# A change to a kernel

A Trainium2 kernel in raw Bass. Each change is traced through the code before it is run; then its result is given, and at the end why.

## The inputs

From the reference program:

~~~python
D_MODEL = 1024
BATCH = 1
SEQ = 256
DEPTH = 2
CTX_LEN = 256
GRID_W = 64
HEAD_DIM = 64
ROPE_THETA = 10000.0
EPS = 1e-6
NEG_INF = -1e30
D_FF = 2816
N_BRANCH = 4
BRANCH_W = 256
WA_Q_HEADS = 4
WA_KV_HEADS = 2
WA_WINDOW = 128
WA_BLOCK = 128
NA_HEADS = 4
NA_ROWS = 8
NA_COLS = 16
NA_QCOLS = 16
NA_KCOLS = 32
GA_Q_HEADS = 4
GA_KV_HEADS = 2
GA_BLOCK = 128
SSM_HEADS = 4
SSM_HEAD_DIM = 64
SSM_GROUPS = 2
SSM_STATE = 128
SSM_CONV = 5
SSM_CHUNK = 128
SSM_INNER = SSM_HEADS * SSM_HEAD_DIM
SSM_CONV_CH = SSM_INNER + 2 * SSM_GROUPS * SSM_STATE
IN_SIZES = (WA_Q_HEADS * HEAD_DIM, WA_KV_HEADS * HEAD_DIM, WA_KV_HEADS * HEAD_DIM,
            NA_HEADS * HEAD_DIM, NA_HEADS * HEAD_DIM, NA_HEADS * HEAD_DIM,
            GA_Q_HEADS * HEAD_DIM, GA_KV_HEADS * HEAD_DIM, GA_KV_HEADS * HEAD_DIM,
            SSM_INNER, SSM_CONV_CH, 2 * SSM_HEADS,
            N_BRANCH * D_MODEL)
kernel_name = 'hybrid_flow_backbone'
~~~

The reference program's inputs, by name, type and shape:

~~~text
x: float32 [1, 256, 1024]
c: float32 [1, 1024]
ctx: float32 [1, 256, 1024]
c_ctx: float32 [1024]
w_mod: float32 [2, 1024, 9216]
b_mod: float32 [2, 9216]
norm_ffn1: float32 [2, 1024]
ffn1_w_gate: float32 [2, 1024, 2816]
ffn1_w_up: float32 [2, 1024, 2816]
ffn1_w_down: float32 [2, 2816, 1024]
norm_mix: float32 [2, 1024]
w_in: float32 [2, 1024, 6920]
b_gate: float32 [2, 4096]
attn_sink: float32 [2, 4]
na_rpb: float32 [2, 4, 15, 31]
qk_norm_q: float32 [2, 64]
qk_norm_k: float32 [2, 64]
ssm_conv_w: float32 [2, 5, 768]
ssm_conv_b: float32 [2, 768]
ssm_dt_bias: float32 [2, 2, 4]
ssm_a_log: float32 [2, 2, 4]
ssm_d: float32 [2, 4]
ssm_norm: float32 [2, 256]
w_branch: float32 [2, 4, 256, 1024]
w_out: float32 [2, 1024, 1024]
norm_ffn2: float32 [2, 1024]
ffn2_w_gate: float32 [2, 1024, 2816]
ffn2_w_up: float32 [2, 1024, 2816]
ffn2_w_down: float32 [2, 2816, 1024]
final_norm: float32 [1024]
~~~

## The kernel

This version passes the check below. Parts that the changes do not touch are left out, as marked.

~~~python
from contextlib import ExitStack
import math
import numpy as np
import concourse.bass as bass
from concourse import mybir
F32 = mybir.dt.float32
F32R = mybir.dt.float32r
ALU = mybir.AluOpType
ACT = mybir.ActivationFunctionType
AX_X = mybir.AxisListType.X
P = 128
LAYERS = 2
D = 1024
DC = D // P
LAT, CTX = 256, 256
TOK = LAT + CTX
FF = 2816
HD = 64
# ... lines 19 to 46 left out
CONST_COLS = {}
# ... lines 48 to 55 left out
def constants():
    c = np.zeros((P, CONSTS), np.float32)
    def put(name, a):
        lo, hi = CONST_COLS[name]
# ... lines 60 to 87 left out
    pos = np.arange(LAT)
# ... lines 89 to 96 left out
class Signal:
# ... lines 98 to 100 left out
    def done(self, ins, step=None):
# ... lines 102 to 106 left out
    def wait(self, eng, step):
        eng.wait_ge(self.sem, self.values.get((self.name, step), self.by))
class Unit:
    def __init__(self, kind, rows, dmas):
        self.kind, self.rows, self.dmas = kind, rows, dmas
SLOTS = 4
SLOT_ROWS = 8
PARTS = [(0, 8), (8, 6), (14, 8)]
MOD_FIRST = 16
AHEAD = 3
# ... lines 117 to 128 left out
HALVED = [(0, (1, 2)), (0, "out"), (0, (2, 2)), (1, (1, 2))]
# ... lines 130 to 133 left out
def plan_units():
    units, first = [], {}
    def stage(name, n, kind, rows, dmas=1):
        first[name] = len(units)
        units.extend(Unit(kind, rows, dmas) for _ in range(n))
# ... lines 139 to 141 left out
        for ffn in (1, 2):
# ... lines 143 to 156 left out
    for u, unit in enumerate(units):
        unit.slot = u % SLOTS
        count[unit.slot] += 16 * unit.dmas
        unit.loaded = count[unit.slot]
        unit.product = products
        products += unit.kind == "product"
    return units, first
def build(nc, values, x, c, ctx_tokens, c_ctx, w_mod, b_mod, norm_ffn1, ffn1_w_gate, ffn1_w_up, ffn1_w_down,
          norm_mix, w_in, b_gate, attn_sink, na_rpb, qk_norm_q, qk_norm_k, ssm_conv_w, ssm_conv_b, ssm_dt_bias,
          ssm_a_log, ssm_d, ssm_norm, w_branch, w_out, norm_ffn2, ffn2_w_gate, ffn2_w_up, ffn2_w_down, final_norm,
# ... lines 167 to 172 stand in the diff
            return where.enter_context(nc.sbuf_tensor(name, shape, dt))
        def signal(name, by=1):
            return Signal(nc, ctx, name, values, by)
        X = sb("X", [P, DC, TOK])
        h_hi = sb("h_hi", [P, DC, TOK], F32R)
        h_lo = sb("h_lo", [P, DC, TOK], F32R)
        raw = [sb(f"raw{s}", [P, SLOT_ROWS, P]) for s in range(SLOTS)]
        w_hi = [sb(f"w_hi{s}", [P, SLOT_ROWS, P], F32R) for s in range(2)]
        w_lo = [sb(f"w_lo{s}", [P, SLOT_ROWS, P], F32R) for s in range(2)]
# ... lines 182 to 215 left out
        wdt_lo = sb("wdt_lo", [P, DC, 8], F32R)
        with ExitStack() as region:
# ... lines 218 to 223 stand in the diff
                K = sb("K", [P, 14, TOK], F32, mixer)
                v_tok = sb("v_tok", [P, 4, 4 * P], F32, mixer)
                x_tok = sb("x_tok", [P, 4, 2 * P], F32, mixer)
                k_swap = sb("k_swap", [P, 2, TOK], F32, mixer)
            with ExitStack() as merge:
                y_hi = sb("y_hi", [P, 8, TOK], F32R, merge)
# ... lines 230 to 239 left out
        bank = [ctx.enter_context(nc.psum_tensor(f"bank{b}", [P, TOK], F32)) for b in range(8)]
        def const(name):
            lo, hi = CONST_COLS[name]
# ... lines 243 to 245 left out
        loaded = [ctx.enter_context(nc.semaphore(f"loaded{s}")) for s in range(SLOTS)]
        unit_done = ctx.enter_context(nc.semaphore("unit_done"))
        hi_made = ctx.enter_context(nc.semaphore("hi_made"))
        lo_made = ctx.enter_context(nc.semaphore("lo_made"))
        hi_used = ctx.enter_context(nc.semaphore("hi_used"))
# ... lines 251 to 281 left out
        h_made = signal("h_made")
# ... lines 283 to 342 left out
        def gates_at(last_layer, t):
            per = 2 if last_layer else 1
# ... lines 345 to 354 left out
        def gate_bank(idx, n):
            at = (idx % 2) * LAT if n == LAT else 0
# ... lines 357 to 372 left out
        def streams(n):
            return range(n // LAT)
# ... lines 375 to 408 left out
        def stream_cols(st):
            return slice(st * LAT, (st + 1) * LAT)
# ... lines 411 to 418 left out
        for (l, ffn), groups in MAC_PHASES.items():
# ... lines 420 to 427 left out
        def _(sp):
# ... lines 429 to 433 left out
            def load(u, i, per, *sources):
                unit = units[u]
                if u >= SLOTS or not isinstance(i, int):
                    old = units[u - SLOTS + per[0]]
                    if old.kind == "mod":
                        sp.wait_ge(unit_done, u - SLOTS + 1 + i * per[0])
                    else:
                        sp.wait_ge(lo_made, old.product - per[1] + 1 + i * per[1])
                for rows, src in sources:
                    sp.dma_start(raw[unit.slot][:, rows[0]:rows[1], :], src).then_inc(loaded[unit.slot], 16)
# ... lines 444 to 455 left out
            for l in range(LAYERS):
                if l == 0:
                    for j in range(MOD_FIRST):
                        unit = units[first["mod"] + j]
                        if j >= SLOTS:
                            sp.wait_ge(unit_done, j - SLOTS + 1)
                        sp.dma_start(raw[unit.slot][:, :, :].rearrange("p r c -> p (r c)").rearrange("p (k n) -> p k n", k=2),
                                     w_mod[0].rearrange("(k p) n -> p k n", p=P)[:, 2 * (j % 4):2 * (j % 4) + 2, j // 4 * 4 * P:(j // 4 + 1) * 4 * P]
                                     ).then_inc(loaded[unit.slot], 16)
                for ffn in (1, 2):
# ... lines 466 to 480 left out
                    for part, (c0, n) in enumerate(PARTS):
# ... lines 482 to 488 left out
                        for again in range(sweep_halves(l, (ffn, part))):
                            stage(first["down", l, ffn, part] + again * DC, DC, lambda j: [((0, n), columns(wd, l, j * P, n, c0))])
            for t in range(2):
# ... lines 492 to 515 stand in the diff
                with eng.Fori(1, n_turns - 1) as i:
# ... lines 517 to 519 left out
        def at(u0, j, i):
            return (u0 + 4 * i + j, 0, (0, 0)) if isinstance(i, int) else (u0 + j, i, (4, 4))
        @block.tensor
# ... lines 523 to 529 stand in the diff
                        if before:
                            before(k)
                        hi, lo = rhs(k)
                        pe.matmul(psum, w_hi[s][:, row0 + k, :], hi, start=(k == 0), stop=False)
                        mm = pe.matmul(psum, w_hi[s][:, row0 + k, :], lo, start=False, stop=False)
                mm.then_inc(hi_used, 1)
                pe.wait_ge(lo_made, unit.product + 1 + i * per[1])
                for psum, row0, rows, rhs, _ in terms:
                    for k in range(rows):
                        mm = pe.matmul(psum, w_lo[s][:, row0 + k, :], rhs(k)[0], start=False, stop=(k == rows - 1))
# ... lines 540 to 546 stand in the diff
                    mm = pe.matmul(psum, w_hi[s][:, k, :], h_lo[:, k, 0:n], start=False, stop=False)
# ... lines 548 to 554 stand in the diff
                mm.then_inc(unit_done, 1)
# ... lines 556 to 562 stand in the diff
                    merged.wait(pe, (l, d - 1 if d < 7 else 5))
                for k in range(4):
                    psum = branch_bank(d, k)[:, 0:n]
                    for c in range(2):
# ... lines 567 to 569 left out
                        pe.matmul(psum, row, y_hi[:, 2 * k + c, 0:n], start=(c == 0), stop=False)
                        mm = pe.matmul(psum, row, y_lo[:, 2 * k + c, 0:n], start=False, stop=False)
                    if k == 3:
                        mm.then_inc(hi_used, 1)
                    for c in range(2):
                        mm = pe.matmul(psum, w_lo[s][:, 2 * k + c, :], y_hi[:, 2 * k + c, 0:n], start=False, stop=(c == 1))
# ... lines 576 to 608 stand in the diff
                cols = stream_cols(st)
                (summed if key == (0, 1) else pooled).wait(pe, (key, DC - 2, st))
                pe.matmul(sum_bank(key, st)[:, cols], const("ones"), wb[:, 1, cols], start=True, stop=False)
                squares.wait(pe, (key, DC - 1, st))
                mm = pe.matmul(sum_bank(key, st)[:, cols], const("ones"), wa[:, (DC - 1) % 2, cols], start=False, stop=True)
                sums.done(mm, (key, st))
            def modulation(i, j):
                unit = units[first["mod"] + 4 * i + j]
                pe.wait_ge(loaded[unit.slot], unit.loaded)
# ... lines 618 to 620 left out
                for k in (2 * j, 2 * j + 1):
                    rows = slice(32 * (k % 4), 32 * (k % 4) + 32)
                    mm = pe.matmul(row_bank(i)[rows, :], cact[:, k, :], two[:, k % 2, :], start=(k < 4), stop=(k >= 4))
                mm.then_inc(unit_done, 1)
# ... lines 625 to 630 left out
            def sum_macs(u):
                for g in sum_after.get(u, ()):
# ... lines 633 to 635 left out
                    elif l == 0 and chunk0 == 3 * DC:
                        vectors.wait(pe, (0, "gate"))
# ... lines 638 to 648 left out
            def up(l, ffn, part, n):
                u0, c0 = first["up", l, ffn, part], inner_first[l, ffn, part]
                for i in range(PARTS[part][1] // 2):
                    start = 0
# ... lines 653 to 659 stand in the diff
                            read = silu_done if j % 2 == 0 else inner_made
                            pe.wait_ge(read, i * 2 + (c0 + j // 2 - 1))
                        product(*at(u0, j, i), (bank[j][:, 0:n], 0, DC, h_rhs(n), None))
                        sum_macs(u0 + 4 * i + j)
            def between(l, name, d):
                key, n = next_norm(l, name)
                if key and (l, name) in HALVED and d == DC:
                    sum_squares(key, 0)
                if key and (l, name) not in HALVED and d == DC - 1:
                    sum_squares(key, 0)
            def down(l, ffn, part, n):
                u0, a0 = first["down", l, ffn, part], add_first[l, (ffn, part)]
                rows = PARTS[part][1]
                last = inner_first[l, ffn, part] + rows
                for d in range(sweep_steps(l, (ffn, part))):
                    if a0 + d >= 2:
                        pe.wait_ge(added, a0 + d - 1)
                    cols = stream_cols(d // DC) if (l, (ffn, part)) in HALVED else slice(0, n)
                    product(u0 + d, 0, (0, 0), (bank[4 + d % 2][:, cols], 0, rows, lambda k: (inner_hi[:, k, cols], inner_lo[:, k, cols]),
                                                (lambda k: pe.wait_ge(inner_lo_made, last - rows + k + 1)) if d == 0 else None))
# ... lines 680 to 753 left out
            for l in range(LAYERS):
                last_layer = l == LAYERS - 1
# ... lines 756 to 777 left out
                for part in range(len(PARTS)):
                    up(l, 1, part, TOK)
                    down(l, 1, part, TOK)
                u0 = first["in", l]
                for pos, c in enumerate(IN_ORDER):
                    if pos >= 4:
                        projected.wait(pe, (l, IN_ORDER[pos - 4]))
# ... lines 785 to 792 stand in the diff
                tasks = attention_tasks(last_layer)
                n_tasks = len(tasks)
                n = tokens(l, "q")
                def score(t):
                    br, i, st, qt = tasks[t]
                    keys = slice(0, TOK) if st == 0 else slice(LAT, TOK)
                    for hh in range(2):
                        if t >= 1:
                            exped.wait(pe, (l, t - 1, hh))
                        rows = slice(HD * hh, HD * hh + HD)
# ... lines 803 to 811 left out
                def turn(t):
# ... lines 813 to 820 left out
                def mix(job):
                    br, i, st, _ = tasks[2 * job]
# ... lines 823 to 853 left out
                for t in range(mixer_turns(last_layer)):
# ... lines 855 to 858 left out
                    for j, idx in enumerate(gates_at(last_layer, t)):
                        if j == 0 and idx >= 1:
                            gate_open.wait(pe, (l, idx - 1))
# ... lines 862 to 887 left out
                for d in range(sweep_steps(l, "out")):
                    pe.wait_ge(added, a0 + d - 1)
                    cols = stream_cols(d // DC) if (l, "out") in HALVED else slice(0, n)
                    if d == 0:
                        merged.wait(pe, (l, 6))
                    product(u0 + d, 0, (0, 0), (bank[4 + d % 2][:, cols], 0, DC, lambda k: (h_hi[:, k, cols], h_lo[:, k, cols]),
                                                (lambda k: h_made.wait(pe, (l, "merged", k))) if d == 0 else None))
# ... lines 895 to 907 left out
        def _(act):
# ... lines 909 to 917 left out
            def root(key, psum_signal, step, psum, dst, scale):
                psum_signal.wait(act, step)
                roots.done(act.activation(dst, psum, ACT.Sqrt, bias=eps_col[0:psum.shape[0], 0:1], scale=scale), key)
            def norm_root(key, st):
                root((key, st), sums, (key, st), sum_bank(key, st)[:, stream_cols(st)], rstd[:, stream_cols(st)], 1.0 / D)
                if key[0] != "final" and key != (0, 1):
                    vectors.wait(act, (key[0], "rest" if key[1] == 2 or key == (0, "mix") else "in"))
            def norm_hi(key, k, st):
# ... lines 926 to 936 stand in the diff
                def body(i):
                    straight = isinstance(i, int)
# ... lines 939 to 945 stand in the diff
                                act.wait_ge(inner_made, i * 2 + (c - 1))
                            act.activation(wa[:, (j // 2) % 2, 0:n], bank[j][:, 0:n], ACT.Silu).then_inc(silu_done, 1)
                        if j % 2 == 1:
                            act.wait_ge(inner_made, i * 2 + (c + 1))
                            act.activation(inner_hi[:, bass.ds(i * 2 + j // 2, 1), 0:n], wb[:, (j // 2) % 2:(j // 2) % 2 + 1, 0:n],
                                           ACT.Copy).then_inc(inner_hi_made, 1)
# ... lines 952 to 954 left out
            def scale_rows(u):
                for g, h in mac_after.get(u, ()):
                    if 1 not in group_streams(g):
                        continue
                    slot = mac_slot[g, h]
                    wm_loaded[slot].wait(act, (g, h))
# ... lines 961 to 972 left out
            def copy_modulation(i):
                act.wait_ge(unit_done, first["mod"] + 4 * i + 4)
                if i >= 2:
                    act.wait_ge(mod_turned, i - 1)
                act.activation(scores[:, i % 2, :], row_bank(i)[:, :], ACT.Copy).then_inc(mod_copied, 1)
            def block_splits(l, name, u0):
                key, n = next_norm(l, name)
                halved = (l, name) in HALVED
# ... lines 981 to 987 stand in the diff
                        if halved and d == DC:
# ... lines 989 to 1044 left out
            for l in range(LAYERS):
                last_layer = l == LAYERS - 1
                if l == 0:
                    for i in range(MOD_FIRST // 4):
# ... lines 1049 to 1061 left out
                        for k in start_chunks(i):
                            pe_start.wait(act, ("x", k))
                            start_copied.done(act.activation(X[:, k, :], bank[1 + k % 3][:, :], ACT.Copy), ("x", k))
                            start_copied.wait(act, ("x", k))
                            square_start(k)
                    for s in range(2):
                        split_hi(act, s)
                    vectors.wait(act, (0, "in"))
# ... lines 1070 to 1089 stand in the diff
                        i = c - XS
                        if i >= 2:
# ... lines 1092 to 1103 left out
                def open_gate(idx, written, psum):
                    k, d = idx // DC, idx % DC
                    act.wait_ge(unit_done, written + 1)
                    if idx < STORED:
                        if idx >= 2:
                            gates_stored[idx % 2].wait(act, (l, idx - 2))
# ... lines 1110 to 1120 left out
                def copy_turned(t):
                    _, _, st, qt = tasks[t]
# ... lines 1123 to 1158 left out
                def store_y(job):
                    br, i, st, _ = tasks[2 * job]
# ... lines 1161 to 1168 left out
                n0 = units[first["gates", l]].product
                last_source = source_turn(last_layer, 7)
                last_turn = mixer_turns(last_layer) - 1
                for t in range(last_turn + 1):
                    for idx in gates_at(last_layer, t - 1):
                        open_gate(idx, first["gates", l] + gates_at(last_layer, t - 1)[-1], gate_bank(idx, n))
                    if 1 <= t <= n_tasks:
                        copy_turned(t - 1)
# ... lines 1177 to 1183 stand in the diff
                    if t == last_source + 3:
                        for g in range(2):
# ... lines 1186 to 1189 left out
                    if t == n_tasks:
                        root((l, "ssm"), prep_done, (l, "ssm"), bank[5][:, 0:n], rstd[:, 0:n], 1.0 / 256)
# ... lines 1192 to 1198 stand in the diff
                    open_gate(idx, first["gates", l] + EARLY - 1, gate_bank(idx, n))
                def split_merged(k):
                    merged.wait(act, (l, k))
                    if k == 0:
                        act.wait_ge(unit_done, first["gate", l, DC - 1] + 1)
                    h_hi_made.done(act.activation(h_hi[:, k, 0:n], Q[:, k, 0:n], ACT.Copy), (l, "merged", k))
# ... lines 1205 to 1218 stand in the diff
            norm_root(("final", 0), 0)
            for t in range(2):
                for half in range(2):
                    pe_start.wait(act, ("out", t, half))
                    ins = act.activation(out_rows[:, t, half * 512:(half + 1) * 512], bank[2 * t + half][:, :], ACT.Copy)
                    start_copied.done(ins, ("out", t))
        @block.vector
        def _(dve):
# ... lines 1227 to 1242 left out
            def norm_scale(key, k, st):
                if k >= 2:
                    h_hi_made.wait(dve, (*key, k - 2, st))
                    h_made.wait(dve, (*key, k - 2, st))
                normed.done(dve.scalar_tensor_tensor(out=wa[:, k % 2, stream_cols(st)], in0=X[:, k, stream_cols(st)], scalar=gain[:, norm_vectors(key), k, st:st + 1],
                                                     in1=rstd[:, stream_cols(st)], op0=ALU.mult, op1=ALU.mult), (*key, k, st))
            def norm_lo(key, k, st):
                normed.wait(dve, (*key, k, st))
                h_hi_made.wait(dve, (*key, k, st))
# ... lines 1252 to 1265 stand in the diff
                def body(i):
                    straight = isinstance(i, int)
                    for j in range(4):
# ... lines 1269 to 1275 stand in the diff
                            if not (straight and c + 2 * i < 2):
                                dve.wait_ge(inner_lo_made, i * 2 + (c - 1))
                            dve.tensor_tensor(wb[:, b, 0:n], bank[j][:, 0:n], wa[:, b, 0:n], ALU.mult).then_inc(inner_made, 1)
                        if j % 2 == 1:
                            dve.wait_ge(inner_hi_made, i * 2 + (c + 1))
                            at_chunk = bass.ds(i * 2 + j // 2, 1)
                            dve.tensor_tensor(inner_lo[:, at_chunk, 0:n], wb[:, b:b + 1, 0:n],
                                              inner_hi[:, at_chunk, 0:n].bitcast(F32), ALU.subtract).then_inc(inner_lo_made, 1)
# ... lines 1284 to 1288 left out
            def multiply_add(u):
                for g, h in mac_after.get(u, ()):
                    l, chunk0 = MAC_GROUPS[g]
                    slot = mac_slot[g, h]
                    acc = mac_acc[g % 2][:, 0, :]
                    wm_loaded[slot].wait(dve, (g, h))
# ... lines 1295 to 1304 left out
            def add_block(l, name, u0, n, gate_i):
                key, _ = next_norm(l, name)
                halved = (l, name) in HALVED
# ... lines 1308 to 1314 stand in the diff
                    for st in [d // DC] if halved else streams(n):
                        ins = dve.scalar_tensor_tensor(out=X[:, d % DC, stream_cols(st)], in0=bank[4 + d % 2][:, stream_cols(st)],
                                                       scalar=gatev[:, gate_i, d % DC, st:st + 1],
# ... lines 1318 to 1324 stand in the diff
                        norm_scale(key, d - DC, 0)
# ... lines 1326 to 1332 stand in the diff
            def modulation_vectors(l, portion):
# ... lines 1334 to 1341 left out
                halves = group_streams(portion_group(l, portion)) if portion != "in" else range(2)
# ... lines 1343 to 1414 left out
            for l in range(LAYERS):
                for g in range(2):
                    for half in range(2):
                        rows = slice(half * HD, (half + 1) * HD)
# ... lines 1419 to 1421 left out
            for l in range(LAYERS):
                last_layer = l == LAYERS - 1
                nq = tokens(l, "q")
                if l == 0:
# ... lines 1426 to 1431 left out
                    for st in range(2):
                        for k in range(DC + 1):
                            if k < DC:
                                norm_scale((0, 1), k, st)
                            if k >= 1:
# ... lines 1437 to 1448 stand in the diff
                for i in range(2):
                    ins = dve.memset(padded[i][:, :, 0:2], 0.0)
# ... lines 1451 to 1457 stand in the diff
                link(dve.tensor_scalar(sink8[:, :], sink8[:, :], BIG, None, ALU.mult))
                bias_ready.wait(dve, l)
                tasks = attention_tasks(last_layer)
# ... lines 1461 to 1477 left out
                def normalise(t):
                    br, _, st, _ = tasks[t]
# ... lines 1480 to 1521 left out
                def split_y(b):
                    y_hi_made.wait(dve, (l, b))
                    y_made.done(dve.tensor_tensor(y_lo[:, b, 0:nq], chunk(QCHUNKS[b])[:, 0:nq], y_hi[:, b, 0:nq].bitcast(F32), ALU.subtract), (l, b))
                n0 = units[first["gates", l]].product
# ... lines 1526 to 1532 stand in the diff
                    for g in range(2):
                        if t == source_turn(last_layer, 4 * g + 3) + 2:
# ... lines 1535 to 1550 left out
                            split_y(b)
# ... lines 1552 to 1561 stand in the diff
                        gate = (gate_slot(d, k) if k < 3 else last_gate(d))[:, 0:nq]
                        if k < 3:
                            branch_done.wait(dve, (l, d, k))
                        else:
                            dve.wait_ge(unit_done, first["branch", l, d] + 1)
                        to = Q[:, d, 0:nq] if k == 0 else gate
                        merging.done(dve.scalar_tensor_tensor(out=to, in0=gate, scalar=1.0, in1=branch_bank(d, k)[:, 0:nq],
                                                              op0=ALU.add, op1=ALU.mult), (l, d, k))
                    for k in range(1, 4):
                        merging.wait(dve, (l, d, k))
                        ins = dve.tensor_tensor(Q[:, d, 0:nq], Q[:, d, 0:nq], (gate_slot(d, k) if k < 3 else last_gate(d))[:, 0:nq], ALU.add)
# ... lines 1573 to 1584 stand in the diff
            norm_invert(("final", 0), 0)
# ... lines 1586 to 1589 left out
        def _(pool):
# ... lines 1591 to 1660 left out
            def mixer_transfers(l):
# ... lines 1662 to 1677 left out
                for idx in range(STORED):
# ... lines 1679 to 1681 left out
                    gate_open.wait(pool, (l, idx))
# ... lines 1683 to 1694 left out
            def add_squares(l, name):
                key, n = next_norm(l, name)
                for st in streams(n):
                    squares.wait(pool, (key, 0, st))
                    for k in range(1, DC - 1):
# ... lines 1700 to 1702 left out
                        before = wa[:, 0, stream_cols(st)] if k == 1 else wb[:, 1, stream_cols(st)]
# ... lines 1704 to 1724 left out
def kernel(**inputs):
# ... lines 1726 to 1732 left out
    for _ in range(2):
        nc = _bacc.Bacc("TRN2", target_bir_lowering=False, num_devices=1)
        args = [nc.dram_tensor(n, a.shape, _mybir.dt.from_np(a.dtype), kind="ExternalInput").ap() for n, a in arrays.items()]
        for i, (shape, dtype) in enumerate(_OUTS):
            args.append(nc.dram_tensor(f"out_{i}_dram", shape, _mybir.dt.from_np(_np.dtype(dtype)), kind="ExternalOutput").ap())
# ... lines 1738 to 1740 left out
~~~

## The check

Each version is built for the chip and then run in the instruction-level simulator with its race detector on. The run must end, and the outputs must be finite and agree with the reference within bounds. A version can fail by a data race, a semaphore race, a deadlock, NaN or inf, wrong values, a read of memory that it has not written, or a refusal by the build. The simulator fills memory that was never written with NaN and refuses most reads of bytes that still belong to an earlier tile.

## Change 1, to the kernel above

~~~diff
--- before.py
+++ after.py
@@ -167,6 +167,18 @@
           consts, out):
     units, first = plan_units()
     product_units = [u for u, unit in enumerate(units) if unit.kind == "product"]
+    quads = [units[first[at]].product for l in range(LAYERS) for at in (("up", l, 1, 0), ("in", l)) + ((("up", l, 2, 0),) if l + 1 < LAYERS else ())]
+    w_slot, w_before, w_next, w_last, turn = [], [], {}, {}, 0
+    for n in range(len(product_units)):
+        place = [n - q for q in quads if 0 <= n - q < 4]
+        if place and place[0] >= 2:
+            w_slot.append(place[0])
+        else:
+            w_slot.append(turn)
+            turn = 1 - turn
+        w_before.append(w_last.get(w_slot[n]))
+        w_last[w_slot[n]] = n
+        w_next[n] = n + 2 if not place else n + 4 if place[0] < 2 else None
     ffn_weights = {1: (ffn1_w_gate, ffn1_w_up, ffn1_w_down), 2: (ffn2_w_gate, ffn2_w_up, ffn2_w_down)}
     with ExitStack() as ctx:
         def sb(name, shape, dt=F32, where=ctx):
@@ -218,6 +230,9 @@
             inner_hi = sb("inner_hi", [P, 8, TOK], F32R, region)
             inner_lo = sb("inner_lo", [P, 8, TOK], F32R, region)
             wm = [sb(f"wm{s}", [P, 2, TOK], F32, region) for s in range(3)]
+            with ExitStack() as seam:
+                w_hi += [sb(f"w_hi{s}", [P, SLOT_ROWS, P], F32R, seam) for s in (2, 3)]
+                w_lo += [sb(f"w_lo{s}", [P, SLOT_ROWS, P], F32R, seam) for s in (2, 3)]
         with ExitStack() as region:
             Q = sb("Q", [P, 8, TOK], F32, region)
             with ExitStack() as mixer:
@@ -492,24 +507,24 @@
                 start_copied.wait(sp, ("out", t))
                 out_stored.done(sp.dma_start(out[0, t * P:(t + 1) * P, :], out_rows[:, t, :]), t)
             out_stored.wait(sp, 1)
-        def split_hi(act, n, i=0, per=(0, 0)):
-            if n >= len(product_units):
+        def split_hi(act, n):
+            if n is None or n >= len(product_units):
                 return
-            unit = units[product_units[n]]
-            act.wait_ge(loaded[unit.slot], unit.loaded + i * (16 * unit.dmas * per[0] // SLOTS))
-            if n >= 2:
-                act.wait_ge(hi_used, n - 1 + i * per[1])
-                act.wait_ge(lo_made, n - 1 + i * per[1])
-            act.activation(w_hi[n % 2][:, 0:unit.rows, :], raw[unit.slot][:, 0:unit.rows, :], ACT.Copy).then_inc(hi_made, 1)
-        def split_lo(dve, n, i=0, per=(0, 0)):
-            if n >= len(product_units):
+            unit, before = units[product_units[n]], w_before[n]
+            act.wait_ge(loaded[unit.slot], unit.loaded)
+            if before is not None:
+                act.wait_ge(hi_used, before + 1)
+                act.wait_ge(lo_made, before + 1)
+            act.activation(w_hi[w_slot[n]][:, 0:unit.rows, :], raw[unit.slot][:, 0:unit.rows, :], ACT.Copy).then_inc(hi_made, 1)
+        def split_lo(dve, n):
+            if n is None or n >= len(product_units):
                 return
-            unit = units[product_units[n]]
-            dve.wait_ge(hi_made, n + 1 + i * per[1])
-            if n >= 2:
-                dve.wait_ge(unit_done, product_units[n - 2] + 1 + i * per[0])
-            dve.tensor_tensor(w_lo[n % 2][:, 0:unit.rows, :], raw[unit.slot][:, 0:unit.rows, :],
-                              w_hi[n % 2][:, 0:unit.rows, :].bitcast(F32), ALU.subtract).then_inc(lo_made, 1)
+            unit, before = units[product_units[n]], w_before[n]
+            dve.wait_ge(hi_made, n + 1)
+            if before is not None:
+                dve.wait_ge(unit_done, product_units[before] + 1)
+            dve.tensor_tensor(w_lo[w_slot[n]][:, 0:unit.rows, :], raw[unit.slot][:, 0:unit.rows, :],
+                              w_hi[w_slot[n]][:, 0:unit.rows, :].bitcast(F32), ALU.subtract).then_inc(lo_made, 1)
         def turns(eng, n_turns, body):
             body(0)
             if n_turns > 2:
@@ -523,7 +538,7 @@
         def _(pe):
             def product(u, i, per, *terms):
                 unit = units[u]
-                s = unit.product % 2
+                s = w_slot[unit.product]
                 pe.wait_ge(hi_made, unit.product + 1 + i * per[1])
                 for psum, row0, rows, rhs, before in terms:
                     for k in range(rows):
@@ -540,7 +555,7 @@
                 mm.then_inc(unit_done, 1)
             def hi_pass(u, psum, n):
                 unit = units[u]
-                s = unit.product % 2
+                s = w_slot[unit.product]
                 pe.wait_ge(hi_made, unit.product + 1)
                 for k in range(DC):
                     pe.matmul(psum, w_hi[s][:, k, :], h_hi[:, k, 0:n], start=(k == 0), stop=False)
@@ -548,7 +563,7 @@
                 mm.then_inc(hi_used, 1)
             def lo_pass(u, psum, n):
                 unit = units[u]
-                s = unit.product % 2
+                s = w_slot[unit.product]
                 pe.wait_ge(lo_made, unit.product + 1)
                 for k in range(DC):
                     mm = pe.matmul(psum, w_lo[s][:, k, :], h_hi[:, k, 0:n], start=False, stop=(k == DC - 1))
@@ -556,7 +571,7 @@
             def branch_product(l, d, n):
                 u = first["branch", l, d]
                 unit = units[u]
-                s = unit.product % 2
+                s = w_slot[unit.product]
                 pe.wait_ge(hi_made, unit.product + 1)
                 pe.wait_ge(lo_made, unit.product + 1)
                 if d > 0 and d != 6:
@@ -576,33 +591,39 @@
                     if k < 3:
                         branch_done.done(mm, (l, d, k))
                 mm.then_inc(unit_done, 1)
-            def first_pair(a, b, n, key, between=None):
-                pe.wait_ge(lo_made, units[a[0]].product + 1 + a[1] * a[2][1])
+            def first_pair(a, b, n, key):
+                pe.wait_ge(lo_made, units[a].product + 1)
                 for st in streams(n):
-                    cols = stream_cols(st)
+                    pair_pass((a, b), st, st == streams(n)[-1], (bank[0], bank[1]), 2 if st == streams(n)[-1] else 4, key)
+            def first_quad(u0, n, key):
+                for st in streams(n):
                     last = st == streams(n)[-1]
-                    behind = 2 if last else 4
-                    for step in range(DC + behind):
-                        if (st, step) == (0, 4) and key != (0, 1) and n > LAT:
-                            sum_squares(key, 1)
-                        for which, ((u, _, _), k) in enumerate(((a, step), (b, step - behind))):
-                            if not 0 <= k < DC:
-                                continue
-                            if which == 0:
-                                h_made.wait(pe, (*key, k, st))
-                            s = units[u].product % 2
-                            psum, hi, lo = bank[which][:, cols], h_hi[:, k, cols], h_lo[:, k, cols]
-                            pe.matmul(psum, w_hi[s][:, k, :], hi, start=(k == 0), stop=False)
-                            mm = pe.matmul(psum, w_hi[s][:, k, :], lo, start=False, stop=False)
-                            if k == DC - 1 and last:
-                                mm.then_inc(hi_used, 1)
-                            if (which, st, k) == (1, 0, 0):
-                                pe.wait_ge(lo_made, units[b[0]].product + 1 + b[1] * b[2][1])
-                            mm = pe.matmul(psum, w_lo[s][:, k, :], hi, start=False, stop=(k == DC - 1))
-                            if k == DC - 1 and last:
-                                mm.then_inc(unit_done, 1)
-                                if which == 0 and between:
-                                    between()
+                    for pair in range(2):
+                        a, b = u0 + 2 * pair, u0 + 2 * pair + 1
+                        pe.wait_ge(lo_made, units[a].product + 1)
+                        pair_pass((a, b), st, last, (bank[2 * pair], bank[2 * pair + 1]), 4 if st == 0 and pair == 0 else 2, key)
+            def pair_pass(pair, st, last, banks, behind, key):
+                cols = stream_cols(st)
+                for step in range(DC + behind):
+                    if (st, step) == (0, 4) and key != (0, 1) and banks[0] is bank[0] and key != (LAYERS - 1, 2):
+                        sum_squares(key, 1)
+                    for which, k in enumerate((step, step - behind)):
+                        if not 0 <= k < DC:
+                            continue
+                        u = pair[which]
+                        if which == 0:
+                            h_made.wait(pe, (*key, k, st))
+                        s = w_slot[units[u].product]
+                        psum, hi, lo = banks[which][:, cols], h_hi[:, k, cols], h_lo[:, k, cols]
+                        pe.matmul(psum, w_hi[s][:, k, :], hi, start=(k == 0), stop=False)
+                        mm = pe.matmul(psum, w_hi[s][:, k, :], lo, start=False, stop=False)
+                        if k == DC - 1 and last:
+                            mm.then_inc(hi_used, 1)
+                        if (which, st, k) == (1, 0, 0):
+                            pe.wait_ge(lo_made, units[u].product + 1)
+                        mm = pe.matmul(psum, w_lo[s][:, k, :], hi, start=False, stop=(k == DC - 1))
+                        if k == DC - 1 and last:
+                            mm.then_inc(unit_done, 1)
             def h_rhs(n):
                 return lambda k: (h_hi[:, k, 0:n], h_lo[:, k, 0:n])
             def sum_squares(key, st):
@@ -653,7 +674,10 @@
                     if part == 0 and i == 0:
                         for j in range(2):
                             pe.wait_ge(silu_done if j == 0 else inner_made, c0)
-                        first_pair(at(u0, 0, 0), at(u0, 1, 0), n, (l, ffn))
+                        if n == TOK:
+                            first_quad(u0, n, (l, ffn))
+                            continue
+                        first_pair(u0, u0 + 1, n, (l, ffn))
                         start = 2
                     for j in range(start, 4):
                         if i > 0:
@@ -785,8 +809,8 @@
                     if pos == 0:
                         const_loads.wait(pe, "all")
                         pe.wait_ge(inner_made, inner_first[l, 1, 2] + PARTS[2][1])
-                        first_pair((u0, 0, (0, 0)), (u0 + 1, 0, (0, 0)), TOK, (l, "mix"))
-                    if pos >= 2:
+                        first_quad(u0, TOK, (l, "mix"))
+                    if pos >= 4:
                         product(u0 + pos, 0, (0, 0), (bank[pos % 4][:, 0:in_tokens(l, c)], 0, DC, h_rhs(in_tokens(l, c)), None))
                     for step, i in PREP.get(pos, ()):
                         prepare(l, step, i)
@@ -926,11 +950,15 @@
                 normed.wait(act, (*key, k, st))
                 h_hi_made.done(act.activation(h_hi[:, k, stream_cols(st)], wa[:, k % 2, stream_cols(st)], ACT.Identity,
                                               bias=mod[:, 3 * norm_vectors(key) * DC + k, st:st + 1]), (*key, k, st))
-            def norm_block(key, halves):
+            def norm_block(key, halves, quad=None):
                 for st in halves:
+                    if quad is not None:
+                        split_hi(act, quad + 2)
                     norm_root(key, st)
                     for k in range(DC):
                         norm_hi(key, k, st)
+                        if quad is not None and k == 1:
+                            split_hi(act, quad + 3)
             def up(l, ffn, part, n):
                 u0, c0 = first["up", l, ffn, part], inner_first[l, ffn, part]
                 n0 = units[u0].product
@@ -939,7 +967,7 @@
                     for j in range(4):
                         _, ii, per = at(u0, j, i)
                         c = c0 + j // 2
-                        split_hi(act, n0 + j + 2 + (4 * i if straight else 0), ii, per)
+                        split_hi(act, w_next[n0 + 4 * i + j])
                         if j % 2 == 0:
                             act.wait_ge(unit_done, u0 + j + 1 + i * 4)
                             if not (straight and c + 2 * i < 2):
@@ -981,7 +1009,7 @@
                 for d in range(sweep_steps(l, name)):
                     if key and d == 0:
                         act.activation(early_root[:, n_roots[key]:n_roots[key] + 1], eps_col[:, 0:1], ACT.Sqrt)
-                    split_hi(act, units[u0].product + d + 2)
+                    split_hi(act, w_next[units[u0 + d].product])
                     if key:
                         act.wait_ge(added, add_first[l, name] + d + 1)
                         square(key, d % DC, d // DC)
@@ -1070,20 +1098,23 @@
                     for st in range(2):
                         for k in range(DC):
                             norm_hi((0, 1), k, st)
+                            if k == DC - 1 and st == 0:
+                                for s in (2, 3):
+                                    split_hi(act, s)
                 else:
-                    norm_block((l, 1), range(1, 2))
+                    norm_block((l, 1), range(1, 2), units[first["up", l, 1, 0]].product)
                 for part in range(len(PARTS)):
                     up(l, 1, part, TOK)
                     if l == 0 and part == 0:
                         const_loads.done(act.dma_start(cst[:, FIRST_CONSTS:CONSTS], consts[:, FIRST_CONSTS:CONSTS]), "all")
                     block_splits(l, (1, part), first["down", l, 1, part])
-                norm_block((l, "mix"), range(1, 2))
+                norm_block((l, "mix"), range(1, 2), units[first["in", l]].product)
                 layer_loads.wait(act, l)
                 act_prepared.done(act.activation(wdt_hi[:, :, :], wdt_raw[:, :, :], ACT.Copy), (l, "wdt_hi"))
                 u0 = first["in", l]
                 for pos, c in enumerate(IN_ORDER):
                     n = in_tokens(l, c)
-                    split_hi(act, units[u0 + pos].product + 2)
+                    split_hi(act, w_next[units[u0 + pos].product])
                     act.wait_ge(unit_done, u0 + pos + 1)
                     src = bank[pos % 4][:, 0:n]
                     if XS <= c < XS + 6:
@@ -1177,7 +1208,7 @@
                     if t < n_tasks:
                         exponents(t)
                     now = gates_at(last_layer, t)
-                    split_hi(act, n0 + now[0] + 2)
+                    split_hi(act, w_next[n0 + now[0]])
                     found = source_at(last_layer, t)
                     if found:
                         decays(*found)
@@ -1192,7 +1223,7 @@
                         for b in range(4):
                             split_y(b)
                     for idx in now[1:]:
-                        split_hi(act, n0 + idx + 2)
+                        split_hi(act, w_next[n0 + idx])
                 for b in range(4, 8):
                     split_y(b)
                 for idx in gates_at(last_layer, last_turn):
@@ -1205,14 +1236,17 @@
                 for d in range(DC):
                     j = d + AHEAD
                     if j < DC:
-                        split_hi(act, units[first["gate", l, j]].product + 2)
+                        split_hi(act, w_next[units[first["gate", l, j]].product])
                         open_gate(STORED + j, first["gate", l, j], bank[6][:, 0:n])
-                    split_hi(act, units[first["branch", l, d]].product + 2)
+                    split_hi(act, w_next[units[first["branch", l, d]].product])
                 for k in range(DC):
                     split_merged(k)
                 block_splits(l, "out", first["out", l])
                 n = tokens(l, "ffn2")
-                norm_block((l, 2), range(1) if last_layer else range(1, 2))
+                if last_layer:
+                    norm_block((l, 2), range(1))
+                else:
+                    norm_block((l, 2), range(1, 2), units[first["up", l, 2, 0]].product)
                 for part in range(len(PARTS)):
                     up(l, 2, part, n)
                     block_splits(l, (2, part), first["down", l, 2, part])
@@ -1252,14 +1286,18 @@
                 h_made.done(dve.scalar_tensor_tensor(out=h_lo[:, k, stream_cols(st)], in0=wa[:, k % 2, stream_cols(st)],
                                                      scalar=mod[:, 3 * norm_vectors(key) * DC + k, st:st + 1],
                                                      in1=h_hi[:, k, stream_cols(st)].bitcast(F32), op0=ALU.add, op1=ALU.subtract), (*key, k, st))
-            def norm_block(key, halves):
+            def norm_block(key, halves, quad=None):
                 for st in halves:
+                    if quad is not None:
+                        split_lo(dve, quad + 2)
                     norm_invert(key, st)
                     for k in range(DC + 1):
                         if k < DC:
                             norm_scale(key, k, st)
                         if k >= 1:
                             norm_lo(key, k - 1, st)
+                        if quad is not None and k == 2:
+                            split_lo(dve, quad + 3)
             def up(l, ffn, part, n):
                 u0, c0 = first["up", l, ffn, part], inner_first[l, ffn, part]
                 n0 = units[u0].product
@@ -1269,7 +1307,7 @@
                         _, ii, per = at(u0, j, i)
                         c = c0 + j // 2
                         b = (j // 2) % 2
-                        split_lo(dve, n0 + j + 2 + (4 * i if straight else 0), ii, per)
+                        split_lo(dve, w_next[n0 + 4 * i + j])
                         if j % 2 == 1:
                             dve.wait_ge(unit_done, u0 + j + 1 + i * 4)
                             dve.wait_ge(silu_done, i * 2 + (c + 1))
@@ -1308,7 +1346,7 @@
                 for d in range(sweep_steps(l, name)):
                     late = halved and DC < d < sweep_steps(l, name) - 1
                     if not halved:
-                        split_lo(dve, units[u0 + d].product + 2)
+                        split_lo(dve, w_next[units[u0 + d].product])
                     for args in next_modulation(l, name, d):
                         modulation_vectors(*args)
                     dve.wait_ge(unit_done, u0 + d + 1)
@@ -1318,7 +1356,7 @@
                                                        in1=X[:, d % DC, stream_cols(st)], op0=ALU.mult, op1=ALU.add)
                     ins.then_inc(added, 1)
                     if halved and not late:
-                        split_lo(dve, units[u0 + d].product + 2)
+                        split_lo(dve, w_next[units[u0 + d].product])
                     if halved and d == DC:
                         norm_invert(key, 0)
                     if halved and d >= DC:
@@ -1326,7 +1364,7 @@
                         if d > DC:
                             norm_lo(key, d - DC - 1, 0)
                     if late:
-                        split_lo(dve, units[u0 + d].product + 2)
+                        split_lo(dve, w_next[units[u0 + d].product])
                     multiply_add(u0 + d)
                 if halved:
                     norm_lo(key, DC - 1, 0)
@@ -1437,12 +1475,15 @@
                                 norm_lo((0, 1), k - 1, st)
                             if (st, k) == (0, 1):
                                 split_lo(dve, 1)
+                            if (st, k) == (0, DC):
+                                for s in (2, 3):
+                                    split_lo(dve, s)
                 else:
-                    norm_block((l, 1), range(1, 2))
+                    norm_block((l, 1), range(1, 2), units[first["up", l, 1, 0]].product)
                 for part in range(len(PARTS)):
                     up(l, 1, part, TOK)
                     add_block(l, (1, part), first["down", l, 1, part], TOK, 0)
-                norm_block((l, "mix"), range(1, 2))
+                norm_block((l, "mix"), range(1, 2), units[first["in", l]].product)
                 act_prepared.wait(dve, (l, "wdt_hi"))
                 prepared.done(dve.tensor_tensor(wdt_lo[:, :, :], wdt_raw[:, :, :], wdt_hi[:, :, :].bitcast(F32), ALU.subtract), (l, "wdt"))
                 u0 = first["in", l]
@@ -1451,7 +1492,7 @@
                     ins = dve.memset(padded[i][:, :, 2 + LAT:4 + LAT], 0.0)
                 pads_cleared.done(ins, l)
                 for pos in range(IN_CHUNKS):
-                    split_lo(dve, units[u0 + pos].product + 2)
+                    split_lo(dve, w_next[units[u0 + pos].product])
                     for step, i in PREP.get(pos, ()):
                         prepare(l, step, i)
                 layer_loads.wait(dve, l)
@@ -1526,7 +1567,7 @@
                 last_turn = mixer_turns(last_layer) - 1
                 for t in range(last_turn + 1):
                     for idx in gates_at(last_layer, t - 1):
-                        split_lo(dve, n0 + idx + 2)
+                        split_lo(dve, w_next[n0 + idx])
                     found = source_at(last_layer, t - 1)
                     if found:
                         weigh(*found)
@@ -1552,10 +1593,10 @@
                 for b in range(4, 8):
                     split_y(b)
                 for idx in gates_at(last_layer, last_turn):
-                    split_lo(dve, n0 + idx + 2)
+                    split_lo(dve, w_next[n0 + idx])
                 for d in range(DC):
                     if d + AHEAD < DC:
-                        split_lo(dve, units[first["gate", l, d + AHEAD]].product + 2)
+                        split_lo(dve, w_next[units[first["gate", l, d + AHEAD]].product])
                     gates_loaded[d % 2].wait(dve, (l, d))
                     gate_open.wait(dve, (l, STORED + d))
                     for k in range(4):
@@ -1573,12 +1614,15 @@
                         if k < 3:
                             link(ins)
                     merged.done(ins, (l, d))
-                    split_lo(dve, units[first["branch", l, d]].product + 2)
+                    split_lo(dve, w_next[units[first["branch", l, d]].product])
                 for k in range(DC):
                     split_h((l, "merged"), nq, Q[:, k, 0:nq], k)
                 add_block(l, "out", first["out", l], nq, 1)
                 n = tokens(l, "ffn2")
-                norm_block((l, 2), range(1) if last_layer else range(1, 2))
+                if last_layer:
+                    norm_block((l, 2), range(1))
+                else:
+                    norm_block((l, 2), range(1, 2), units[first["up", l, 2, 0]].product)
                 for part in range(len(PARTS)):
                     up(l, 2, part, n)
                     add_block(l, (2, part), first["down", l, 2, part], n, 2)
~~~

### Trace

1. Hunks in order.
- Setup adds `quads`, `w_slot`, `w_before`, `w_next`.
- `seam` adds `w_hi2/3` and `w_lo2/3`.
- `split_hi`/`split_lo` lose `i` and `per`, index by `w_slot`, and wait on `w_before` (`hi_used`, `lo_made`, `unit_done`).
- `product`, `hi_pass`, `lo_pass`, `branch_product` take `s` from `w_slot`.
- `first_pair` is rewritten over `pair_pass`; `first_quad` writes banks 0-3.
- PE `up` and the `in` loop start with `first_quad`; `continue` skips j=2,3 at i=0.
- ACT and DVE `norm_block` gain `quad` and split q+2, q+3. Layer 0 splits 2, 3 inside its opening norm.
- All other splits go through `w_next`. The last `(l, 2)` norm has no quad.

2. Slot arithmetic at the first quad, q=0. n=0 has place 0 and slot 0; n=1 has slot 1; n=2 and 3 have slots 2 and 3; n=4 has slot 0 with `w_before`=0; n=5 has slot 1 with before=1; n=6 has slot 0 with before=4. `w_next` gives 0→4, 1→5, 2→None, 3→None, 4→6. Before a later quad, q-2→q and q-1→q+1, then `norm_block` supplies q+2 and q+3, then q→q+4. The split sequence stays consecutive, so the counted waits `hi_made >= n+1` and `lo_made >= n+1` still name the right product.

3. Does reuse of a slot stay protected? `act.wait_ge(hi_used, before + 1)` and `lo_made` cover `w_hi`; `unit_done` of `product_units[before]` covers `w_lo`. In `pair_pass` both increments come at `k == DC - 1 and last`. Pair 0 finishes a at step 7 and b at step 9 in the last stream, then pair 1 follows, so increments arrive in product order. This closes.

4. Space and aliasing, per partition. Region one holds 16+16+12 = 44 KiB, plus a seam of 4 × 4 KiB, so it ends at 60 KiB. Region two with the mixer holds Q 16, K 28, `v_tok` 8, `x_tok` 4, `k_swap` 4, again 60 KiB. There is no growth over the mixer's extent. The seam lies over `v_tok`, `x_tok` and `k_swap`. Their writers stand in left-out lines. PE issues its preparation for pos 0 only after `first_quad`, so data reaching them through later PE work follows the reads of slots 2 and 3. Any other writer cannot be judged from the printed lines.

5. Can the new splits deadlock? In `norm_block` ACT issues split_hi(q+2), root, norm_hi 0, norm_hi 1, split_hi(q+3). DVE issues split_lo(q+2), invert, scale 0, scale 1, lo 0, scale 2, lo 1, split_lo(q+3). The last needs `hi_made >= q+4`; ACT reaches it after `normed` for k=1, which DVE gave earlier. The root needs `sum_squares(key, 1)`, which PE issues at step 4 of pair 0, before it needs q+2. Raw tile q+3 needs `lo_made` of q-1, already past. No cycle appears.

6. PE `up` with `continue` skips `sum_macs(u0 + 2)` and `sum_macs(u0 + 3)` at i=0. Whether `sum_after` holds those units is decided in left-out lines. The indexing `w_next[n0 + 4 * i + j]` also needs an integer `i`; the call of `body` is left out, though PE's own loop is a plain `range`. Neither is taken as a finding.

7. Now the weight reads of `pair_pass`. Does the second unit's `w_hi` have a wait in front? For `which == 1` at k=0 the order is: `pe.matmul(psum, w_hi[s][:, k, :], hi, ...)`, the same with `lo`, and only then `pe.wait_ge(lo_made, units[u].product + 1)`. The function holds no `hi_made` wait. Its cover must come from elsewhere.

8. Pair 0, b = q+1, at a later seam: `behind` is 4, and at step 4 `sum_squares(key, 1)` runs before b's first matmul. It waits for `squares` (key, 7, 1), which ACT's `square` produces after `added` for the last d, and ACT issues split_hi(q+1) ahead of that. The squares signal orders pair 0. At (0,1), products 0 and 1 are split before the norm whose `h_made` PE waits for, so that pair is covered too.

9. Pair 1, b = q+3, st 0, `behind` = 2. Before it PE has `pe.wait_ge(lo_made, units[a].product + 1)` with a = q+2, hence `lo_made >= q+3`. That proves split_lo(q+2), which had waited for `hi_made >= q+3`, meaning product q+2's hi. Product q+3's hi raises `hi_made` to q+4. Steps 0, 1 and 2 wait for `h_made` at st 0, k 0..2, all earlier. `sum_squares` is skipped because `banks[0] is bank[0]` is false. Then b reads `w_hi[3]`.

10. At a later seam, ACT issues split_hi(q+3) after norm_hi of k=1 in stream 1. PE in pair 1 of stream 0 has waited for nothing from stream 1's norm; the last such thing is the squares signal, earlier on ACT. So ACT's write of `w_hi[3]` and PE's read of it have no semaphore path. The wait that would prove it, `lo_made >= q+4`, stands two matmuls too late.

11. The same test on the very first quad, real numbers. ACT issues norm_hi(7, 0), split_hi(2), split_hi(3). DVE does split_lo(2) after `hi_made >= 3`, and PE starts pair 1 at `lo_made >= 3`. Even all of `h_made` at st 0 precedes split_hi(3). PE's read of slot 3 at step 2 is unordered with the ACT write. By the Trainium skill's architecture page the engines run in parallel and synchronize only through semaphores, so issue positions on ACT and PE give nothing.

12. Would stale bytes really be read there? By the ScalarE page's formula a 1024-element copy takes about 1.04 µs. The DVE subtraction for unit 2 takes about 1.2 µs by the Vector page's fp32 figure and starts at about the same time as split_hi(3). The copy probably finishes first, so values would often be right and NaN need not appear. The missing order remains regardless of that luck.

13. Weighing. Slot order, reuse, space and deadlock close on printed lines. The skipped `sum_macs` and the seam's other writers stay open. The unordered ACT write against the PE read of `w_hi[3]` follows from fully printed code at every quad, the first included. The forecast is that the race detector reports this pair, ahead of any NaN.

Verdict before the run: it fails with a data race (chance of passing: 10 in 100).

### Result

The version failed with a data race.

~~~text
RaceCondition: Single-core race (core 0)
READ(w_hi3) without proper synchronization with prior op WRITE(w_hi3) which is Activation instruction #58, but this READ is only synchronized with Activation instructions through #57.
Prior Instruction I-15324 : ACT Activation wait:S[loaded3]>=80 out=[dt.float32r@w_hi3_set:[[1024, 128], [1, 1024]]] in=[dt.float32@raw3_set:[[1024, 128], [1, 1024]], 0, 1, 0] func=ActivationFunctionType.Copy  update:S[hi_made]++1
Current Instruction I-1460 :  PE Matmult out=[dt.float32@bank3_set:[[512, 128], [1, 256]]] in=[dt.float32r@h_hi_set:[[4096, 128], [1, 256]], dt.float32r@w_hi3_set:[[1024, 128], [1, 128]]] start_tensor_calc=True stop_tensor_calc=False tile_size=(128, 128) tile_position=(0, 0) 
~~~

## Trying a fix

Steps 7 to 11 found this fault. The message's `w_hi3` write is Activation instruction #58, waiting on `loaded3`; the `PE Matmult` into `bank3` is synchronized only through #57. `pair_pass` must wait on `hi_made` for its second unit before that unit's first read.

~~~diff
--- before.py
+++ after.py
@@ -616,4 +616,6 @@
                         s = w_slot[units[u].product]
                         psum, hi, lo = banks[which][:, cols], h_hi[:, k, cols], h_lo[:, k, cols]
+                        if (which, st, k) == (1, 0, 0):
+                            pe.wait_ge(hi_made, units[u].product + 1)
                         pe.matmul(psum, w_hi[s][:, k, :], hi, start=(k == 0), stop=False)
                         mm = pe.matmul(psum, w_hi[s][:, k, :], lo, start=False, stop=False)
~~~

The wait orders the second unit's `w_hi` write before its first read in every pair. At a later seam `split_hi(q+3)` needs the root of stream 1, whose sums PE issues in pair 0, so no cycle appears; the existing `lo_made` wait already needed the same progress. Slot counts and space are unchanged. The skipped `sum_macs` calls, the left-out bank of the sums and the seam's other users may still hide a second fault. Chance of passing: 66 in 100.

The patched version passed the check.

The run confirms that the added order suffices for the check; the patched version was not run on a chip. The patch cures the fault: the two `w_hi` matmuls now follow the write of the tile that they read, and they may still run ahead of that unit's `split_lo`. "`pair_pass` must wait on `hi_made`" is too strong: the existing `lo_made` wait moved ahead of them would order them too. In pair 0 the new wait is redundant.

## Why change 1 failed

A count met by product q+2's split proves nothing of product q+3's, whose hi raises `hi_made` to q+4. Before the change this matmul order served only the first pair, whose second split ACT issued before work that PE awaited: the stream-0 norm or the squares.

A chip could be harmed too (not run): PE could multiply by unwritten or partly written weights.

The trace in hindsight. The forecast was right. Steps 7, 9 and 11 decided it.

Step 1 is false in "All other splits go through `w_next`": the opening `split_hi(act, s)` for `range(2)` and `split_lo(dve, 1)` stay direct. It is also too broad in "PE `up` and the `in` loop start with `first_quad`": in `up` only part 0 with `n == TOK` does, and part 0 with a smaller `n` keeps `first_pair`.

Step 10's "the last such thing is the squares signal" concerns only stream 1's norm. By step 9, `lo_made >= q+3` also orders PE after split_hi(q+2), which ACT issues after the squares and still ahead of split_hi(q+3).

Step 11 is inexact in "Even all of `h_made` at st 0 precedes split_hi(3)": the last of them waits for norm_hi(7, 0), but nothing orders it before or after split_hi(3). The finding needs only that no `h_made` at st 0 waits for split_hi(3), and that holds.

Step 6 rested on left-out lines. The patched version keeps the `continue` and the `w_next` indexing, so neither fails the check. Step 4 left the seam's other writers open, and they pass as well. The later seams of step 10 follow from code, but the message shows only the first quad. Step 12's timing is an estimate, not run.

To carry over. When a helper that reads a tile before its own wait is reused for further tiles, check that some wait ahead of the read can be met only after that tile's write. A count met by the pair's first unit does not by itself cover the second.
